# A change to a kernel

A Trainium2 kernel in Tile. Each change is traced through the code before it is run; then its result is given, and at the end why.

## The inputs

From the reference program:

~~~python
D_MODEL = 1024
BATCH = 1
SEQ = 1024
DEPTH = 2
N_MIXERS = 4
DN_ALPHA = (2.0 * DEPTH) ** 0.25
DN_BETA = (8.0 * DEPTH) ** -0.25
LN_EPS = 1e-5
GDN_HEADS = 8
GDN_DK = D_MODEL // GDN_HEADS
GDN_DV = D_MODEL // GDN_HEADS
GDN_CONV = 4
GDN_CHUNK = 64
RET_HEADS = 4
RET_DK = D_MODEL // RET_HEADS
RET_DV = 2 * D_MODEL // RET_HEADS
RET_CHUNK = 128
RET_ROPE_BASE = 10000.0
GMLP_CHUNK = 128
GMLP_WIDTH = 2 * D_MODEL
GMLP_GROUPS = 8
SB_HEADS = 16
SB_DH = D_MODEL // SB_HEADS
SB_BLOCK = 128
FFN_HIDDEN = ((8 * D_MODEL // 3 + 255) // 256) * 256
FFN_CONV = 3
kernel_name = 'hybrid_interleaved_gdn_ret_gmlp_sb_trunk'
F32 = jnp.float32
_drawn_inputs = setup_inputs
def setup_inputs(seed: int = 0) -> dict:
    key = jax.random.key(seed)
    ks = jax.random.split(key, 32)
    D, F = D_MODEL, FFN_HIDDEN
    def nrm(i, shape, scale):
        return jax.random.normal(ks[i], shape, F32) * scale
    gdn_qkv = 2 * GDN_HEADS * GDN_DK + GDN_HEADS * GDN_DV
    gdn_in = gdn_qkv + GDN_HEADS * GDN_DV + 2 * GDN_HEADS
    ret_in = 2 * RET_HEADS * RET_DK + 2 * RET_HEADS * RET_DV
    a_vals = jax.random.uniform(ks[14], (GDN_HEADS,), F32, 1.0, 16.0)
    dt = jnp.exp(jax.random.uniform(ks[15], (GDN_HEADS,), F32, math.log(1e-3), math.log(1e-1)))
    return {
        'x': nrm(0, (BATCH, SEQ, D), 1.0),
        'c': nrm(1, (BATCH, D), 1.0),
        'cond_w': nrm(2, (D, D), D ** -0.5),
        'cond_b': nrm(3, (D,), 0.01),
        'ada_w': nrm(4, (DEPTH, D, 6 * D), 0.1 * D ** -0.5),
        'ada_b': nrm(5, (DEPTH, 6 * D), 0.01),
        'ln_g': 1.0 + nrm(6, (DEPTH, 2, D), 0.02),
        'ln_b': nrm(7, (DEPTH, 2, D), 0.02),
        'ffn_up': nrm(8, (DEPTH, D, 2 * F), D ** -0.5),
        'ffn_conv_w': nrm(9, (DEPTH, FFN_CONV, F), FFN_CONV ** -0.5),
        'ffn_conv_b': nrm(10, (DEPTH, F), 0.01),
        'ffn_down': nrm(11, (DEPTH, F, D), DN_BETA * F ** -0.5),
        'gdn_w_in': nrm(12, (D, gdn_in), D ** -0.5),
        'gdn_conv_w': nrm(13, (GDN_CONV, gdn_qkv), GDN_CONV ** -0.5),
        'gdn_a_log': jnp.log(a_vals),
        'gdn_dt_bias': dt + jnp.log(-jnp.expm1(-dt)),
        'gdn_norm_w': 1.0 + nrm(16, (GDN_DV,), 0.02),
        'gdn_w_out': nrm(17, (GDN_HEADS * GDN_DV, D), DN_BETA * (GDN_HEADS * GDN_DV) ** -0.5),
        'ret_w_in': nrm(18, (D, ret_in), D ** -0.5),
        'ret_w_out': nrm(19, (RET_HEADS * RET_DV, D), DN_BETA * (RET_HEADS * RET_DV) ** -0.5),
        'gmlp_w_in': nrm(20, (D, 2 * GMLP_WIDTH), D ** -0.5),
        'gmlp_ln_g': 1.0 + nrm(21, (GMLP_WIDTH,), 0.02),
        'gmlp_ln_b': nrm(22, (GMLP_WIDTH,), 0.02),
        'gmlp_w_s': nrm(23, (GMLP_GROUPS, GMLP_CHUNK, GMLP_CHUNK), GMLP_CHUNK ** -0.5),
        'gmlp_b_s': 1.0 + nrm(24, (GMLP_GROUPS, GMLP_CHUNK), 0.01),
        'gmlp_w_out': nrm(25, (GMLP_WIDTH, D), DN_BETA * GMLP_WIDTH ** -0.5),
        'sb_w_in': nrm(26, (D, 3 * D), D ** -0.5),
        'sb_w_out': nrm(27, (D, D), DN_BETA * D ** -0.5),
    }
def setup_inputs(seed=0):
    import zlib
    import numpy as np
    out = dict(_drawn_inputs(seed))
    spreads = {}
    factors = {'cond_b': 32.393, 'ada_b': 4.77, 'ffn_conv_b': 8.0, 'gdn_norm_w': 22.961}
    for name, (base, spread) in spreads.items():
        noise = np.random.default_rng([zlib.crc32(name.encode()), seed]).standard_normal(out[name].shape)
        drawn = base * np.exp(spread * noise) if base else spread * noise
        out[name] = __import__('jax').numpy.asarray(drawn.astype(out[name].dtype))
    for name, factor in factors.items():
        out[name] = (out[name] * factor).astype(out[name].dtype)
    return out
~~~

## The kernel

This version passes the check below.

~~~python
import math
from contextlib import ExitStack, nullcontext
import numpy as np
import concourse.bass as bass
from concourse import mybir
from concourse._compat import with_exitstack
F32 = mybir.dt.float32
F32R = mybir.dt.float32r
AF = mybir.ActivationFunctionType
ALU = mybir.AluOpType
AX = mybir.AxisListType
P = 128
D = 1024
S = 1024
KT = D // P
HALF = 512
NCH = S // P
GH = 8
RH = 4
F = 2816
NF = F // P
ALPHA = 4.0 ** 0.25
LN_EPS = 1e-5
@with_exitstack
def trunk_kernel(ctx: ExitStack, tc, A):
    nc = tc.nc
    pe, act, dve, pool, sp = nc.tensor, nc.scalar, nc.vector, nc.gpsimd, nc.sync
    cp = ctx.enter_context(tc.tile_pool(name="cp", bufs=1))
    sb = ctx.enter_context(tc.tile_pool(name="sb", bufs=1))
    ps = ctx.enter_context(tc.tile_pool(name="ps", bufs=4, space=bass.MemoryType.PSUM))
    dr = ctx.enter_context(tc.tile_pool(name="dr", bufs=1, space=bass.MemoryType.DRAM))
    BUFS = {"hTa": 8, "hTb": 8, "qkv": 10, "aux": 8, "lane": 4, "cv": 4, "ada": 1,
            "wr": 2, "wh": 2, "wl": 2, "t2": 3, "sm": 14, "sm2": 6, "st": 8, "s8": 6, "S": 4, "qx": 3}
    def tl(tag, shape, dt=F32, name=None):
        return sb.tile(shape, dt, tag=tag, name=name or tag, bufs=BUFS[tag])
    def ct(name, shape, dt=F32):
        return cp.tile(shape, dt, tag=name, name=name)
    def acc_tile():
        return ps.tile([P, HALF], F32, tag="acc", name="acc", bufs=4)
    def mm_tile():
        return ps.tile([P, HALF], F32, tag="mm", name="mm", bufs=2)
    def sc_tile():
        return ps.tile([P, HALF], F32, tag="sc", name="sc", bufs=2)
    def acc4():
        return [acc_tile(), acc_tile(), acc_tile(), acc_tile()]
    def bc(ap, n):
        return ap.unsqueeze(2).to_broadcast([ap.shape[0], ap.shape[1], n])
    def bm(ap, n):
        return ap.unsqueeze(1).to_broadcast([ap.shape[0], n, ap.shape[1]])
    def v4(ap):
        return ap.rearrange("p (c f) -> p c f", f=P)
    def flat(ap):
        return ap.rearrange("p a b -> p (a b)")
    def hs(half):
        return slice(half * HALF, (half + 1) * HALF)
    xs = [dr.tile([S, D], F32, tag=f"xs{i}", name=f"xs{i}") for i in range(3)]
    oTd = [dr.tile([GH, P, S], F32, tag="oTd0", name="oTd0"),
           dr.tile([16, P, S], F32, tag="oTd1", name="oTd1")]
    def split(dst_h, dst_l, src):
        act.activation(dst_h, src, AF.Copy)
        dve.tensor_sub(dst_l, src, dst_h)
    def kn(ap):
        return ap.rearrange("p (k n) -> p k n", n=P)
    def load_w(src, tags=("wh", "wl")):
        wr = tl("wr", [P, D])
        sp.dma_start(wr, src)
        wh = tl(tags[0], [P, D], F32R, name="wh")
        wl = tl(tags[1], [P, D], F32R, name="wl")
        split(wh, wl, wr)
        return kn(wh), kn(wl)
    def mm3(acc, w, k, hl, first, last):
        wh, wl = w
        pe.matmul(acc, wl[:, k], hl[:, 0], start=first, stop=False)
        pe.matmul(acc, wh[:, k], hl[:, 1], start=False, stop=False)
        pe.matmul(acc, wh[:, k], hl[:, 0], start=False, stop=last)
    bg = []
    def bg_step(n=1):
        for _ in range(n):
            if bg:
                bg.pop(0)()
    def gemm_feat(src, hT_, step=True):
        w = load_w(src)
        accs = [acc_tile() for _ in hT_]
        for a, ht in zip(accs, hT_):
            for k in range(KT):
                mm3(a, w, k, ht[k], k == 0, k == KT - 1)
        if step:
            bg_step()
        return accs
    cT = ct("cT", [P, KT])
    sp.dma_start(cT, A["cT"])
    ones = ct("ones", [P, P])
    pool.memset(ones, 1.0)
    mhalf = ct("mhalf", [P, NCH])
    pool.memset(mhalf, -0.5)
    phalf = ct("phalf", [P, NCH])
    pool.memset(phalf, 0.5)
    def mv_unit(a, src, vec, k, tag="wr"):
        wr = tl(tag, [P, D], name="mvw")
        sp.dma_start(wr, src)
        if k == 0:
            dve.tensor_scalar(a, wr, vec[:, 0:1], None, ALU.mult)
        else:
            dve.scalar_tensor_tensor(a, wr, vec[:, k:k + 1], a, ALU.mult, ALU.add)
    def col_sum(a, n=KT):
        pt = mm_tile()
        for j in range(n):
            pe.matmul(pt[:, j:j + 1], a[:, j * P:(j + 1) * P], ones[:, 0:1], start=True, stop=True)
        return pt
    a0 = tl("qkv", [P, D], name="a0")
    for k in range(KT):
        mv_unit(a0, A["cond_w"][k * P:(k + 1) * P, :], cT, k, "qkv")
    vc = ct("vc", [P, VC["n"]])
    sp.dma_start(vc, A["vcols"])
    cst = ct("cst", [P, 5 * P])
    sp.dma_start(cst, A["cst"])
    ident, m_incl, m_low, m_a, m_b = [cst[:, i * P:(i + 1) * P] for i in range(5)]
    def vcol(name):
        a, n = VC[name]
        return vc[:, a:a + n]
    pt = col_sum(a0)
    e = ct("e", [P, KT])
    dve.tensor_add(e, pt[:, 0:KT], vcol("cond_b"))
    act.activation(e, e, AF.Silu)
    ada_b, ln_gc, ln_bc = vcol("ada_b"), vcol("ln_g"), vcol("ln_b")
    vecs = {}
    rows = {}
    def bias_cols(i, j):
        return ada_b[:, i * 48 + j * 8:i * 48 + j * 8 + 8]
    anchor = {}
    def after(key):
        return tc.issue_after(anchor[key].ins) if key in anchor else nullcontext()
    def row_load(src, key=None, eng=sp):
        t = tl("aux", [P, D], name="rowb")
        with after(key):
            eng.dma_start(t, src.to_broadcast([P, D]))
        return t
    def bg_ada(i, j, kind):
        box = {}
        def unit(nh, kp):
            if kp == 0:
                box["a"] = tl("ada", [P, HALF])
            a = box["a"]
            wr = tl("wr", [P, 2, HALF], name="mvw")
            c0 = j * D + nh * HALF
            sp.dma_start(wr, A["ada_w"][i, kp * 256:(kp + 1) * 256, c0:c0 + HALF].rearrange("(a p) n -> p a n", p=P))
            for kk in range(2):
                k = kp * 2 + kk
                if k == 0:
                    dve.tensor_scalar(a, wr[:, 0], e[:, 0:1], None, ALU.mult)
                else:
                    dve.scalar_tensor_tensor(a, wr[:, kk], e[:, k:k + 1], a, ALU.mult, ALU.add)
            if kp < KT // 2 - 1:
                return
            if kind == "col":
                if nh == 0:
                    vecs[i, j] = ct(f"v{i}{j}", [P, KT])
                gs = slice(4 * nh, 4 * nh + 4)
                v, b = vecs[i, j][:, gs], bias_cols(i, j)[:, gs]
                pt = col_sum(a, 4)[:, 0:4]
                if j in (1, 4):
                    dve.scalar_tensor_tensor(v, pt, 1.0, b, ALU.add, ALU.add)
                else:
                    dve.tensor_add(v, pt, b)
            else:
                if nh == 0:
                    rows[i, j] = row_load(A["ada_b"][i:i + 1, j * D:(j + 1) * D], ("x", i))
                g = rows[i, j][:, hs(nh)]
                pt = mm_tile()
                pe.matmul(pt, ones, a, start=True, stop=True)
                dve.scalar_tensor_tensor(g, pt, 1.0, g, ALU.add, ALU.add)
        for nh in range(2):
            for kp in range(KT // 2):
                bg.append(lambda nh=nh, kp=kp: unit(nh, kp))
    def fold(i, which, ln_idx):
        sh, sc = vecs[i, 3 * which], vecs[i, 1 + 3 * which]
        g = ln_gc[:, ln_idx * 8:ln_idx * 8 + 8]
        b = ln_bc[:, ln_idx * 8:ln_idx * 8 + 8]
        scale = ct(f"fs{i}{which}", [P, KT])
        shift = ct(f"fh{i}{which}", [P, KT])
        dve.tensor_mul(scale, sc, g)
        dve.tensor_mul(shift, sc, b)
        dve.tensor_add(shift, shift, sh)
        return scale, shift
    def build_one(tag, xts, scale, shift, f):
        pt = mm_tile()
        for t in range(4):
            pe.transpose(pt[:, t * P:(t + 1) * P], xts[t][:, f * P:(f + 1) * P], ident)
        tmp = tl("t2", [P, HALF])
        dve.tensor_scalar(tmp, pt, scale[:, f:f + 1], shift[:, f:f + 1], ALU.mult, ALU.add)
        ht = tl(tag, [P, 2, HALF], F32R)
        split(ht[:, 0], ht[:, 1], tmp)
        return ht
    def build_hT(tag, xts, scale, shift, fr=range(KT)):
        return [build_one(tag, xts, scale, shift, f) for f in fr]
    def load_row(src, half, t, key=None, tag="lane"):
        xt = tl(tag, [P, D], name="xt")
        r0 = half * HALF + t * P
        with after(key):
            sp.dma_start(xt, src[r0:r0 + P, :])
        return xt
    def load_rows(src, half):
        return [load_row(src, half, t) for t in range(4)]
    def proj_ln(half, nk, get_hl, wsrc, xsrc, G, key=None, final=None, hooks=(), per=2, tag="lane"):
        hooks = list(hooks)
        xts = []
        loads = [lambda t=t: xts.append(load_row(xsrc, half, t, key, tag[:4].strip("0"))) for t in range(4)]
        if tag == "lane":
            hooks = hooks + loads
        else:
            hooks = [h for p in zip(loads, hooks[:4]) for h in p] + hooks[4:] if hooks else loads
        stats = [tl("st", [P, 2, 6]) for _ in range(4)]
        def mmt(acc, t, hl, w, kk, first, last):
            sl = slice(t * P, (t + 1) * P)
            wh, wl = w
            ns = slice(kk * 4, kk * 4 + 4)
            pe.matmul(acc, hl[:, 1, sl], wh[:, ns], start=first, stop=False)
            pe.matmul(acc, hl[:, 0, sl], wl[:, ns], start=False, stop=False)
            pe.matmul(acc, hl[:, 0, sl], wh[:, ns], start=False, stop=last)
        for nh in range(2):
            accs = acc4()
            tail = []
            for kp in range(nk // 2):
                w = load_w(wsrc[nh, kp])
                for kk in range(2):
                    k = kp * 2 + kk
                    hl = get_hl(half, k)
                    if kp >= nk // 2 - 2:
                        tail.append((hl, w, kk))
                        continue
                    for t in range(4):
                        mmt(accs[t], t, hl, w, kk, k == 0, False)
                bg_step()
                for _ in range(per):
                    if hooks:
                        hooks.pop(0)()
            if nh == 0:
                while len(xts) < 4:
                    hooks.pop(0)()
            for t in range(4):
                for n, (hl, w, kk) in enumerate(tail):
                    mmt(accs[t], t, hl, w, kk, False, n == 3)
                tmp = tl("t2", [P, HALF])
                dve.tensor_mul(tmp, accs[t], G[:, hs(nh)])
                xv = xts[t][:, hs(nh)]
                dve.scalar_tensor_tensor(xv, xv, ALPHA, tmp, ALU.mult, ALU.add)
                dve.bn_stats(stats[t][:, nh], xv)
                if nh == 1:
                    xt = xts[t]
                    mv = tl("s8", [P, 4], name="mv")
                    dve.bn_aggr(mv[:, 0:2], stats[t])
                    dve.tensor_scalar(mv[:, 2:3], mv[:, 1:2], LN_EPS, None, ALU.add)
                    pool.tensor_tensor(mv[:, 3:4], mv[:, 2:3], mhalf[:, 0:1], ALU.pow)
                    if final is None:
                        dve.tensor_scalar(xt, xt, mv[:, 0:1], mv[:, 3:4], ALU.subtract, ALU.mult)
                    else:
                        (gB, bB), dst = final
                        r0 = half * HALF + t * P
                        for h2 in range(2):
                            dve.scalar_tensor_tensor(xt[:, hs(h2)], xt[:, hs(h2)], mv[:, 0:1], gB[:, hs(h2)],
                                                     ALU.subtract, ALU.mult)
                            dve.scalar_tensor_tensor(xt[:, hs(h2)], xt[:, hs(h2)], mv[:, 3:4], bB[:, hs(h2)],
                                                     ALU.mult, ALU.add)
                            sp.dma_start(dst[r0:r0 + P, hs(h2)], xt[:, hs(h2)])
        while hooks:
            hooks.pop(0)()
        return xts
    def ln_store(half, t, xts, gB, bB, dst, key):
        xt = xts[t]
        r0 = half * HALF + t * P
        pool.tensor_tensor(xt, xt, gB, ALU.mult)
        pool.tensor_tensor(xt, xt, bB, ALU.add)
        anchor[key] = pool.dma_start(dst[r0:r0 + P, :], xt)
    def ln_hooks(half, xts, tag, vecs2, out, gB, bB, dst, key):
        def build(f):
            out.append(build_one(tag, xts, *vecs2(), f))
        return ([lambda f=f: build(f) for f in range(KT)]
                + [lambda t=t: ln_store(half, t, xts, gB, bB, dst, key) for t in range(4)])
    xin = A["x"]
    gdn_cw = vcol("gdn_conv")
    norm_w = vcol("norm_w")
    def conv_half(tile_idx, acc, half, o, prev):
        raw = tl("cv", [P, 516], name="raw")
        if half == 0:
            pool.memset(raw[:, 0:3], 0.0)
        else:
            pool.tensor_copy(raw[:, 0:3], prev[:, HALF:HALF + 3])
        act.activation(raw[:, 3:515], acc, AF.Copy)
        w = gdn_cw[:, tile_idx * 4:tile_idx * 4 + 4]
        oh = o[:, hs(half)]
        act.activation(oh, acc, AF.Copy, scale=w[:, 3:4])
        for j in range(1, 4):
            dve.scalar_tensor_tensor(oh, raw[:, 3 - j:515 - j], w[:, 3 - j:4 - j], oh, ALU.mult, ALU.add)
        act.activation(oh, oh, AF.Silu)
        return raw
    feats = {}
    def conv_tile(ti):
        accs = gemm_feat(A["gdn_wqkv"][ti], hT)
        o = tl("qkv", [P, S], name="qkv")
        r = conv_half(ti, accs[0], 0, o, None)
        conv_half(ti, accs[1], 1, o, r)
        feats[ti] = o
    sc1 = ct("v01", [P, KT])
    sh1 = ct("v00", [P, KT])
    hT = [[], []]
    xt0 = None
    ws = None
    accs0 = None
    first = [None, GH, GH + 1, 0]
    for g in range(2):
        a1 = tl("qkv", [P, D], name="a1")
        for k in range(KT):
            mv_unit(a1, A["ada0"][g, k], e, k, "qkv")
        if g == 0:
            xt0 = load_rows(xin, 0)
            ws = []
            for n, ti in enumerate(first):
                src = A["gdn_wab"] if ti is None else A["gdn_wqkv"][ti]
                ws.append(load_w(src, ("wh", "wl") if n < 2 else ("aux", "aux")))
            accs0 = acc4()
        pt = col_sum(a1)
        gs = slice(4 * g, 4 * g + 4)
        dve.scalar_tensor_tensor(sc1[:, gs], pt[:, 0:4], 1.0, bias_cols(0, 1)[:, gs], ALU.add, ALU.add)
        dve.tensor_add(sh1[:, gs], pt[:, 4:8], bias_cols(0, 0)[:, gs])
        hT[0] += build_hT("hTa", xt0, sc1, sh1, range(4 * g, 4 * g + 4))
        for k in range(4 * g, 4 * g + 4):
            for n in range(4):
                mm3(accs0[n], ws[n], k, hT[0][k], k == 0, k == KT - 1)
    hT[1] = build_hT("hTb", load_rows(xin, 1), sc1, sh1)
    abh = []
    prevs = {}
    for half in range(2):
        for n, ti in enumerate(first):
            if half == 0:
                acc = accs0[n]
            else:
                acc = acc_tile()
                for k in range(KT):
                    mm3(acc, ws[n], k, hT[1][k], k == 0, k == KT - 1)
            if ti is None:
                t = tl("cv", [P, 516], name="ab")
                act.activation(t[:, 0:HALF], acc, AF.Copy)
                abh.append(t)
            else:
                if half == 0:
                    feats[ti] = tl("qkv", [P, S], name="qkv")
                prevs[ti] = conv_half(ti, acc, half, feats[ti], prevs.get(ti))
    dtb = ct("dtb", [P, GH])
    sp.dma_start(dtb, A["gdn_dt_bias"].to_broadcast([P, GH]))
    nea = ct("nea", [P, GH])
    sp.dma_start(nea, A["gdn_a_log"].to_broadcast([P, GH]))
    m_lowr = ct("m_lowr", [P, P], F32R)
    act.activation(m_lowr, m_low, AF.Copy)
    def c64(name, dt=F32):
        return ct(name, [P, NCH, GH], dt)
    g64 = c64("g64")
    beta = c64("beta")
    for q4 in range(2):
        pt = mm_tile()
        for c in range(4):
            pe.transpose(pt[:, c * P:(c + 1) * P], abh[q4][:, c * P:(c + 1) * P], ident)
        pv = v4(pt)
        cs = slice(q4 * 4, (q4 + 1) * 4)
        dve.tensor_tensor(g64[:, cs], pv[:, :, 0:GH], bm(dtb, 4), ALU.add)
        act.activation(beta[:, cs], pv[:, :, GH:2 * GH], AF.Sigmoid)
    sp1 = c64("sp1")
    dve.tensor_scalar(sp1, g64, -1.0, None, ALU.mult)
    dve.tensor_tensor(sp1, sp1, g64, ALU.min)
    act.activation(sp1, sp1, AF.Exp)
    act.activation(nea, nea, AF.Exp)
    act.activation(sp1, sp1, AF.Ln, bias=1.0)
    dve.tensor_scalar(g64, g64, 0.0, None, ALU.max)
    dve.tensor_add(g64, g64, sp1)
    dve.tensor_scalar(nea, nea, -1.0, None, ALU.mult)
    dve.tensor_tensor(g64, g64, bm(nea, NCH), ALU.mult)
    g2d = flat(g64)
    pt = mm_tile()
    pe.matmul(pt[:, 0:64], m_incl, g2d, start=True, stop=True)
    pe.matmul(pt[:, 64:128], m_low, g2d, start=True, stop=True)
    pe.matmul(pt[:, 128:192], ones, g2d, start=True, stop=True)
    eg = ct("eg", [P, 3, NCH, GH])
    act.activation(eg.rearrange("p a c h -> p (a c h)"), pt[:, 0:192], AF.Exp)
    egc, edl, egl = eg[:, 0], eg[:, 1], eg[:, 2]
    negc = c64("negc")
    dve.tensor_scalar(negc, egc, -1.0, None, ALU.mult)
    gh64 = c64("gh64", F32R)
    dve.tensor_copy(gh64, g64)
    gl64 = c64("gl64", F32R)
    dve.tensor_sub(gl64, g64, gh64)
    def ssq4(src, dst):
        sq = tl("t2", [P, HALF])
        act.activation(sq, src, AF.Square)
        dve.tensor_reduce(dst, v4(sq), AX.X, ALU.add)
    def trans4(src, q4):
        pt = mm_tile()
        for c in range(4):
            n = q4 * 4 + c
            pe.transpose(pt[:, c * P:(c + 1) * P], src[:, n * P:(n + 1) * P], ident)
        return pt
    U, DT, vr, R = {}, {}, {}, {}
    cj, ir = {}, {}
    RTX = {}
    def q4s(q4):
        return slice(q4 * 4, (q4 + 1) * 4)
    def decay(h):
        gmh = tl("lane", [P, NCH, P], F32R, name="gmh")
        pool.tensor_tensor(gmh, bm(m_incl, NCH), bc(gh64[:, :, h], P), ALU.mult)
        gml = tl("lane", [P, NCH, P], F32R, name="gml")
        pool.tensor_tensor(gml, bm(m_incl, NCH), bc(gl64[:, :, h], P), ALU.mult)
        return gmh, gml
    def decay_exp(dst, gm):
        for q4 in range(2):
            pt = mm_tile()
            pe.matmul(pt, m_lowr, gm[1][:, q4s(q4)], start=True, stop=False)
            pe.matmul(pt, m_lowr, gm[0][:, q4s(q4)], start=False, stop=True)
            act.activation(dst[:, q4s(q4)], v4(pt), AF.Exp)
    def t_path(heads):
        X = tl("lane", [P, 32, 32], name="X")
        pool.memset(X[:, :, 16:32], 0.0)
        for hh, h in enumerate(heads):
            kf = feats[GH + h]
            sk = tl("sm", [P, NCH], name="sk")
            for q4 in range(2):
                ssq4(trans4(kf, q4), sk[:, q4s(q4)])
            dve.tensor_scalar(sk, sk, 1e-6, None, ALU.add)
            cj[h] = tl("sm", [P, NCH], name="cj")
            dve.reciprocal(cj[h], sk)
            dve.tensor_tensor(cj[h], cj[h], beta[:, :, h], ALU.mult)
            ir[h] = tl("sm", [P, NCH], name="ir")
            pool.tensor_tensor(ir[h], sk, phalf, ALU.pow)
            gm = decay(h)
            D0 = tl("lane", [P, NCH, P], name="D0")
            decay_exp(D0, gm)
            U[h] = tl("aux", [P, NCH, P], name="U")
            for q4 in range(2):
                pt = mm_tile()
                for c in range(4):
                    n = q4 * 4 + c
                    ks = kf[:, n * P:(n + 1) * P]
                    pe.matmul(pt[:, c * P:(c + 1) * P], ks, ks, start=True, stop=True)
                for c in range(4):
                    n = q4 * 4 + c
                    dve.scalar_tensor_tensor(U[h][:, n], pt[:, c * P:(c + 1) * P], cj[h][:, n:n + 1],
                                             D0[:, n], ALU.mult, ALU.mult)
            for b in range(4):
                bs = slice(32 * b, 32 * b + 32)
                act.activation(X[bs, :, hh * 8:hh * 8 + 8].rearrange("p i c -> p c i"), U[h][bs, :, bs], AF.Copy)
        Y = tl("lane", [P, 32, 32], name="Y")
        dve.transpose(flat(Y), flat(X))
        T = tl("lane", [P, 32, 32], name="T")
        pool.memset(T, 0.0)
        pool.memset(flat(T)[:, 0:1024:33], 1.0)
        tmp = tl("lane", [P, 32, 32], name="tmpl")
        for j in range(31):
            ni, nj = 31 - j, j + 1
            tv = flat(tmp)[:, 0:ni * nj].rearrange("p (i j) -> p i j", j=nj)
            pool.tensor_tensor(tv, bc(Y[:, j + 1:, j], nj), bm(T[:, j, 0:nj], ni), ALU.mult)
            ts_ = T[:, j + 1:, 0:nj]
            pool.tensor_tensor(ts_, ts_, tv, ALU.subtract)
        RX = tl("lane", [P, 32, 32], name="RX")
        dve.transpose(flat(RX), flat(T))
        TP = tl("lane", [P, 32, 32], name="TP")
        act.activation(TP, T.rearrange("p i j -> p j i"), AF.Copy)
        TX = tl("lane", [P, 32, 32], name="TX")
        dve.transpose(flat(TX), flat(TP))
        RTX[heads] = (RX, TX)
    def merge(heads):
        RX, TX = RTX[heads]
        T0 = tl("lane", [P, 2, NCH, 64], name="T0")
        for hh, h in enumerate(heads):
            q, kf, v = feats[h], feats[GH + h], feats[2 * GH + h]
            vr[h] = tl("aux", [P, NCH, P], name="vr")
            for q4 in range(2):
                dve.tensor_tensor(vr[h][:, q4s(q4)], v4(trans4(v, q4)), bc(ir[h][:, q4s(q4)], P), ALU.mult)
            Rh = R[h] = v4(v)
            Th = T0[:, hh]
            pool.memset(Rh, 0.0)
            pool.memset(Th[0:32, :, 32:64], 0.0)
            ch = slice(hh * 8, hh * 8 + 8)
            for b in range(4):
                bs = slice(32 * b, 32 * b + 32)
                act.activation(Rh[bs, :, bs], RX[bs, :, ch].rearrange("p i c -> p c i"), AF.Copy)
                if b < 3:
                    cs = slice(32, 64) if b == 1 else slice(0, 32)
                    act.activation(Th[bs, :, cs], TX[bs, :, ch].rearrange("p i c -> p c i"), AF.Copy)
            Uh = U[h]
            pa, pb = mm_tile(), mm_tile()
            xa = tl("t2", [P, HALF], name="xa")
            for o in (0, 64):
                lo, hi = slice(o, o + 32), slice(o + 32, o + 64)
                for n in range(NCH):
                    pe.matmul(pa[hi, 32 * n:32 * n + 32], Uh[lo, n, hi], Th[lo, n, 0:32], start=True, stop=True)
                act.activation(xa[hi, 0:256], pa[hi, 0:256], AF.Copy)
                for n in range(NCH):
                    xc = xa[hi, 32 * n:32 * n + 32]
                    pe.matmul(pb[lo, 32 * n:32 * n + 32], xc, Rh[hi, n, hi], start=True, stop=True)
                    if o == 0:
                        pe.matmul(pb[hi, 256 + 32 * n:288 + 32 * n], Rh[hi, n, hi], xc, start=True, stop=True)
                dve.tensor_scalar(Rh[lo, :, hi], pb[lo, 0:256].rearrange("p (c f) -> p c f", f=32), -1.0, None,
                                  ALU.mult)
                if o == 0:
                    dve.tensor_scalar(Th[hi, :, 0:32], pb[hi, 256:512].rearrange("p (c f) -> p c f", f=32), -1.0,
                                      None, ALU.mult)
            lo, hi = slice(0, 64), slice(64, 128)
            pa, pb = mm_tile(), mm_tile()
            xb = tl("t2", [P, HALF], name="xb")
            for n in range(NCH):
                pe.matmul(pa[hi, 64 * n:64 * n + 64], Uh[lo, n, hi], Th[lo, n], start=True, stop=True)
            act.activation(xb[hi], pa[hi], AF.Copy)
            for n in range(NCH):
                pe.matmul(pb[lo, 64 * n:64 * n + 64], xb[hi, 64 * n:64 * n + 64], Rh[hi, n, hi], start=True, stop=True)
            dve.tensor_scalar(Rh[lo, :, hi], pb[lo].rearrange("p (c f) -> p c f", f=64), -1.0, None, ALU.mult)
        for h in heads:
            q, kf = feats[h], feats[GH + h]
            DT[h] = tl("aux", [P, NCH, P], name="DT")
            decay_exp(DT[h], decay(h))
            pool.tensor_tensor(DT[h], DT[h], bm(m_incl, NCH), ALU.mult)
            kd = U[h]
            for q4 in range(2):
                dve.tensor_tensor(kd[:, q4s(q4)], v4(trans4(kf, q4)), bc(edl[:, q4s(q4), h], P), ALU.mult)
            for q4 in range(2):
                pt = mm_tile()
                for c in range(4):
                    n = q4 * 4 + c
                    sl = slice(n * P, (n + 1) * P)
                    pe.matmul(pt[:, c * P:(c + 1) * P], kf[:, sl], q[:, sl], start=True, stop=True)
                dve.tensor_tensor(DT[h][:, q4s(q4)], DT[h][:, q4s(q4)], v4(pt), ALU.mult)
    def scan(heads):
        St = {h: None for h in heads}
        for n in range(NCH):
            for h in heads:
                q, kf = feats[h], feats[GH + h]
                sl = slice(n * P, (n + 1) * P)
                pc = sc_tile()
                p1, p2, p3, p4 = [pc[:, i * P:(i + 1) * P] for i in range(4)]
                if n == 0:
                    u = vr[h][:, 0]
                else:
                    pe.matmul(p1, kf[:, sl], St[h], start=True, stop=True)
                    pe.matmul(p4, q[:, sl], St[h], start=True, stop=True)
                    u = tl("S", [P, P], name="u")
                    dve.scalar_tensor_tensor(u, p1, negc[:, n, h:h + 1], vr[h][:, n], ALU.mult, ALU.add)
                    act.activation(vr[h][:, n], p4, AF.Copy, scale=egc[:, n, h:h + 1])
                pe.matmul(p2, R[h][:, n], u, start=True, stop=True)
                w = tl("S", [P, P], name="w")
                act.activation(w, p2, AF.Copy, scale=cj[h][:, n:n + 1])
                if n < NCH - 1:
                    pe.matmul(p1, U[h][:, n], w, start=True, stop=True)
                pe.matmul(p3, DT[h][:, n], w, start=True, stop=True)
                if n < NCH - 1:
                    if h == heads[0]:
                        Sp = tl("qx", [P, 2, P], name="Sp")
                    Sn = Sp[:, h - heads[0]]
                    if n == 0:
                        dve.tensor_copy(Sn, p1)
                    else:
                        dve.scalar_tensor_tensor(Sn, St[h], egl[:, n, h:h + 1], p1, ALU.mult, ALU.add)
                    St[h] = Sn
                if n == 0:
                    act.activation(vr[h][:, n], p3, AF.Copy)
                else:
                    dve.tensor_add(vr[h][:, n], vr[h][:, n], p3)
        for h in heads:
            q = feats[h]
            sq_ = tl("sm2", [P, NCH], name="sq_")
            so = tl("sm2", [P, NCH], name="so")
            for q4 in range(2):
                pt = sc_tile()
                for c in range(4):
                    n = q4 * 4 + c
                    pe.transpose(pt[:, c * P:(c + 1) * P], q[:, n * P:(n + 1) * P], ident)
                d = DT[h][:, q4s(q4)]
                act.activation(d, v4(pt), AF.Square)
                dve.tensor_reduce(sq_[:, q4s(q4)], d, AX.X, ALU.add)
                act.activation(d, vr[h][:, q4s(q4)], AF.Square)
                dve.tensor_reduce(so[:, q4s(q4)], d, AX.X, ALU.add)
            dve.tensor_scalar(sq_, sq_, 1e-6, float(P), ALU.add, ALU.mult)
            rq = tl("sm2", [P, NCH], name="rq")
            pool.tensor_tensor(rq, sq_, mhalf, ALU.pow)
            dve.tensor_tensor(so, so, rq, ALU.mult)
            dve.tensor_tensor(so, so, rq, ALU.mult)
            dve.tensor_scalar(so, so, 1.0 / P, 1e-6, ALU.mult, ALU.add)
            pool.tensor_tensor(so, so, mhalf, ALU.pow)
            dve.tensor_tensor(so, so, rq, ALU.mult)
            dve.tensor_tensor(vr[h], vr[h], bc(so, P), ALU.mult)
            for q4 in range(2):
                pt = sc_tile()
                for c in range(4):
                    pe.transpose(pt[:, c * P:(c + 1) * P], vr[h][:, q4 * 4 + c], ident)
                d = DT[h][:, q4s(q4)]
                act.activation(d, v4(pt), AF.Copy)
                act.dma_start(oTd[0][h, :, hs(q4)], flat(d))
    bg_ada(0, 4, "col")
    bg_ada(0, 3, "col")
    def kg(heads):
        for h in heads:
            if GH + h not in feats:
                conv_tile(GH + h)
    def qvg(heads):
        for h in heads:
            if h not in feats:
                conv_tile(h)
            conv_tile(2 * GH + h)
    pairs = [(2 * p, 2 * p + 1) for p in range(GH // 2)]
    kg(pairs[0])
    t_path(pairs[0])
    qvg(pairs[0])
    for p, heads in enumerate(pairs):
        merge(heads)
        scan(heads)
        if p + 1 < len(pairs):
            kg(pairs[p + 1])
            t_path(pairs[p + 1])
            qvg(pairs[p + 1])
    def gate_phase(units, mixer, n, norm, tags):
        raws = []
        for k in range(n):
            accs = gemm_feat(units[k], hT)
            gs = []
            for hf in range(2):
                cv = tl("cv", [P, 516], name="sg")
                act.activation(cv[:, 0:HALF], accs[hf], AF.Silu)
                gs.append(cv)
            raw = tl(tags[k], [P, S], name="raw")
            anchor["x", mixer] = sp.dma_start(raw, oTd[mixer][k])
            for hf in range(2):
                rv, gv = raw[:, hs(hf)], gs[hf][:, 0:HALF]
                if norm is not None:
                    dve.scalar_tensor_tensor(rv, rv, norm, gv, ALU.mult, ALU.mult)
                else:
                    dve.tensor_tensor(rv, rv, gv, ALU.mult)
            raws.append(raw)
        return raws
    def out_hl(raws):
        def get(half, k):
            hl = tl("hTb", [P, 2, HALF], F32R, name="hl")
            split(hl[:, 0], hl[:, 1], raws[k][:, hs(half)])
            return hl
        return get
    def layer_tail(i, raws, nk, wout, xsrc, x_mid, x_out, ln_next, final):
        G1 = rows[i, 2]
        gB = row_load(A["ln_g"][2 * i:2 * i + 1, :], ("x", i))
        bB = row_load(A["ln_b"][2 * i:2 * i + 1, :], ("x", i))
        sc2, sh2 = fold(i, 1, 2 * i)
        get = out_hl(raws)
        hTs = [[], []]
        xts = proj_ln(0, nk, get, wout, xsrc, G1, ("x", i), tag="aux" if nk == GH else "lane")
        hooks = ln_hooks(0, xts, "hTa", lambda: (sc2, sh2), hTs[0], gB, bB, x_mid, ("mid", i))
        xts = proj_ln(1, nk, get, wout, xsrc, G1, ("x", i), hooks=hooks, tag="lane0" if nk == GH else "lane")
        hooks = ln_hooks(1, xts, "hTa", lambda: (sc2, sh2), hTs[1], gB, bB, x_mid, ("mid", i))
        bg_ada(i, 5, "row")
        if i == 0:
            for j in (1, 0, 4, 3):
                bg_ada(1, j, "col")
        hist = cp.tile([P, NF, 2], F32, tag="ffn_hist", name=f"ffn_hist{i}", bufs=1)
        pool.memset(hist, 0.0)
        cw = vcol(f"ffn_conv{i}")
        cb = vcol(f"ffn_convb{i}")
        outs = [[], []]
        gb2 = []
        for half in range(2):
            acts = []
            for f in range(NF):
                pg, = gemm_feat(A["ffn_up"][i, 2 * f], [hTs[half]], f % 2 == 0)
                pu, = gemm_feat(A["ffn_up"][i, 2 * f + 1], [hTs[half]], f % 2 == 1 or half == 0)
                g = tl("cv", [P, 516], name="g")
                o = tl("cv", [P, 516], name="o")[:, 0:HALF]
                pool.tensor_copy(g[:, 0:2], hist[:, f])
                act.activation(g[:, 2:514], pg, AF.Copy)
                if half == 0:
                    pool.tensor_copy(hist[:, f], g[:, 512:514])
                w = cw[:, 3 * f:3 * f + 3]
                dve.tensor_scalar(o, g[:, 2:514], w[:, 2:3], None, ALU.mult)
                dve.scalar_tensor_tensor(o, g[:, 1:513], w[:, 1:2], o, ALU.mult, ALU.add)
                dve.scalar_tensor_tensor(o, g[:, 0:512], w[:, 0:1], o, ALU.mult, ALU.add)
                act.activation(o, o, AF.Silu, bias=cb[:, f:f + 1])
                dve.tensor_mul(o, o, pu)
                tag = "qkv" if f < 10 else ("aux" if f < 14 else "hTb")
                a = tl(tag, [P, 2, HALF], F32R, name="act")
                split(a[:, 0], a[:, 1], o)
                acts.append(a)
            if half == 0:
                def gbl():
                    for nm in ("ln_g", "ln_b"):
                        gb2.append(row_load(A[nm][2 * i + 1:2 * i + 2, :], ("mid", i), pool))
                hooks.append(gbl)
            xts = proj_ln(half, NF, lambda hf, k: acts[k], A["ffn_down"][i], x_mid, rows[i, 5], None,
                          (gb2, x_out) if final else None, hooks)
            hooks = []
            if not final:
                hooks = ln_hooks(half, xts, "hTa" if half == 0 else "hTb", ln_next, outs[half],
                                 gb2[0], gb2[1], x_out, ("out", i))
                if half == 1:
                    for h in hooks:
                        h()
        return outs
    bg_ada(0, 2, "row")
    raws = gate_phase(A["gdn_wz"], 0, GH, norm_w, ["qkv"] * GH)
    fbox = {}
    def next0():
        if not fbox:
            while bg:
                bg_step()
            fbox["f"] = fold(1, 0, 1)
        return fbox["f"]
    hT = layer_tail(0, raws, GH, A["gdn_wout"], xin, xs[0], xs[1], next0, False)
    dx = tl("lane", [P, 2, RH * P], name="dx")
    with after(("out", 0)):
        pool.dma_start(dx, A["dx"])
    dmask, xiB = dx[:, 0], dx[:, 1]
    zeta = vcol("zeta")
    gamma_c = [float(np.exp(np.float32(P) * np.log(np.float32(1.0) - np.float32(2.0) ** np.float32(-5.0 - h))))
               for h in range(RH)]
    cos = tl("aux", [P, S], name="cos")
    with after(("out", 0)):
        pool.dma_start(cos, A["cosT"])
    sin = tl("aux", [P, S], name="sin")
    with after(("out", 0)):
        pool.dma_start(sin, A["sinT"])
    def rope(u0, tag):
        accs = [gemm_feat(A["ret_wqk"][u0 + j], hT) for j in range(2)]
        o1 = tl(tag, [P, S], name="o1")
        o2 = tl(tag, [P, S], name="o2")
        for hf in range(2):
            t = []
            for j in range(2):
                cv = tl("cv", [P, 516], name="rt")
                act.activation(cv[:, 0:HALF], accs[j][hf], AF.Copy)
                t.append(cv[:, 0:HALF])
            bd = [tl("cv", [P, 516], name="bd")[:, 0:HALF] for _ in range(2)]
            a1, a2 = o1[:, hs(hf)], o2[:, hs(hf)]
            dve.tensor_mul(a1, t[0], cos[:, hs(hf)])
            pool.tensor_tensor(bd[0], t[1], sin[:, hs(hf)], ALU.mult)
            dve.tensor_mul(a2, t[0], sin[:, hs(hf)])
            pool.tensor_tensor(bd[1], t[1], cos[:, hs(hf)], ALU.mult)
            dve.tensor_sub(a1, a1, bd[0])
            dve.tensor_add(a2, a2, bd[1])
        return o1, o2
    def ret_v(h, half):
        accs = acc4()
        for kp in range(4):
            wh, wl = load_w(A["ret_wv"][h, kp])
            for kk in range(2):
                kt = kp * 2 + kk
                hl = hT[half][kt]
                ns = slice(kk * 4, kk * 4 + 4)
                for t in range(4):
                    ts_ = slice(t * P, (t + 1) * P)
                    pe.matmul(accs[t], hl[:, 1, ts_], wh[:, ns], start=(kt == 0), stop=False)
                    pe.matmul(accs[t], hl[:, 0, ts_], wl[:, ns], start=False, stop=False)
                    pe.matmul(accs[t], hl[:, 0, ts_], wh[:, ns], start=False, stop=(kt == KT - 1))
            bg_step()
        out = []
        for t2 in range(2):
            vv = tl("qkv", [P, 2, HALF], name="vv")
            for t in range(2):
                act.activation(vv[:, t], accs[t2 * 2 + t], AF.Copy)
            out.append(vv)
        return out
    def ret_inner(h, q, k, vt):
        St = None
        for n in range(NCH):
            sl = slice(n * P, (n + 1) * P)
            v = vt[n // 2][:, n % 2]
            vhl = tl("lane", [P, 2, HALF], F32R, name="vhl")
            split(vhl[:, 0], vhl[:, 1], v)
            p1 = mm_tile()
            for j in range(2):
                pe.matmul(p1[:, 0:P], k[j][:, sl], q[j][:, sl], start=(j == 0), stop=(j == 1))
            sT = tl("S", [P, P], name="sT")
            dve.tensor_mul(sT, p1[:, 0:P], dmask[:, h * P:(h + 1) * P])
            sThl = tl("qx", [P, 2, P], F32R, name="sThl")
            split(sThl[:, 0], sThl[:, 1], sT)
            if n > 0:
                qx = tl("qx", [P, 2, P])
                for j in range(2):
                    pool.tensor_tensor(qx[:, j], q[j][:, sl], xiB[:, h * P:(h + 1) * P], ALU.mult)
            if n < NCH - 1:
                pk = mm_tile()
                for j in range(2):
                    pe.transpose(pk[:, j * P:(j + 1) * P], k[j][:, sl], ident)
                kz = tl("qx", [P, 2, P], name="kz")
                act.activation(flat(kz), pk[:, 0:2 * P], AF.Copy, scale=zeta[:, h:h + 1])
                kzhl = tl("t2", [P, 2, 2, P], F32R, name="kzhl")
                split(kzhl[:, 0], kzhl[:, 1], kz)
                Sn = tl("lane", [P, 2, HALF], name="Sr")
                for j in range(2):
                    p2 = sc_tile()
                    pe.matmul(p2, kzhl[:, 1, j], vhl[:, 0], start=True, stop=False)
                    pe.matmul(p2, kzhl[:, 0, j], vhl[:, 1], start=False, stop=False)
                    pe.matmul(p2, kzhl[:, 0, j], vhl[:, 0], start=False, stop=True)
                    if n == 0:
                        dve.tensor_copy(Sn[:, j], p2)
                    else:
                        dve.scalar_tensor_tensor(Sn[:, j], St[:, j], gamma_c[h], p2, ALU.mult, ALU.add)
            po = sc_tile()
            pe.matmul(po, sThl[:, 1], vhl[:, 0], start=True, stop=False)
            pe.matmul(po, sThl[:, 0], vhl[:, 1], start=False, stop=False)
            pe.matmul(po, sThl[:, 0], vhl[:, 0], start=False, stop=(n == 0))
            if n > 0:
                for j in range(2):
                    pe.matmul(po, qx[:, j], St[:, j], start=False, stop=(j == 1))
            if n < NCH - 1:
                St = Sn
            st = tl("st", [P, 2, 6], name="rst")
            dve.bn_stats(st[:, 0], po)
            mv = tl("s8", [P, 4], name="mv")
            dve.bn_aggr(mv[:, 0:2], st[:, 0])
            dve.tensor_scalar(mv[:, 2:3], mv[:, 1:2], 1e-6, None, ALU.add)
            pool.tensor_tensor(mv[:, 3:4], mv[:, 2:3], mhalf[:, 0:1], ALU.pow)
            on = tl("t2", [P, HALF], name="on")
            dve.tensor_scalar(on, po, mv[:, 0:1], mv[:, 3:4], ALU.subtract, ALU.mult)
            pt = mm_tile()
            for j in range(4):
                pe.transpose(pt[:, j * P:(j + 1) * P], on[:, j * P:(j + 1) * P], ident)
            ot = tl("t2", [P, HALF], name="ot")
            act.activation(ot, pt, AF.Copy)
            act.dma_start(oTd[1][4 * h:4 * h + 4, :, sl].rearrange("j p t -> p j t"), v4(ot))
    v00 = ret_v(0, 0)
    for h in range(RH):
        if h == 0:
            va = v00
        else:
            va = None
        q = rope(2 * h, "aux")
        k = rope(8 + 2 * h, "aux")
        if va is None:
            va = ret_v(h, 0)
        vb = ret_v(h, 1)
        ret_inner(h, q, k, va + vb)
    bg_ada(1, 2, "row")
    raws = gate_phase(A["ret_wg"], 1, 16, None, ["qkv"] * 10 + ["aux"] * 4 + ["hTb"] * 2)
    layer_tail(1, raws, 16, A["ret_wout"], xs[1], xs[2], A["out"], None, True)
_PARTS = [("cond_b", 8), ("ada_b", 96), ("ln_g", 32), ("ln_b", 32), ("gdn_conv", 96), ("norm_w", 1),
          ("ffn_conv0", 3 * NF), ("ffn_conv1", 3 * NF), ("ffn_convb0", NF), ("ffn_convb1", NF), ("zeta", RH)]
VC = {}
_at = 0
for _n, _w in _PARTS:
    VC[_n] = (_at, _w)
    _at += _w
VC["n"] = _at
def _units(w):
    k, n = w.shape
    return w.reshape(k // P, P, n // P, P).transpose(2, 1, 0, 3).reshape(n // P, P, (k // P) * P)
def _kunits(w):
    k, n = w.shape
    return w.reshape(k // 256, 2, P, n // HALF, HALF).transpose(3, 0, 2, 1, 4).reshape(n // HALF, k // 256, P, 1024)
def _cols(v):
    return v.reshape(-1, P).T
def _constants():
    f = np.float32
    i = np.arange(P)
    ma = np.zeros((P, P), f)
    for s in (0, 64):
        ma[s:s + 32, s + 32:s + 64] = 1
    mb = np.zeros((P, P), f)
    mb[0:64, 64:128] = 1
    c = {"cst": np.concatenate([np.eye(P, dtype=f), (i[None, :] >= i[:, None]).astype(f),
                                (i[:, None] > i[None, :]).astype(f), ma, mb], axis=1)}
    lg = np.log(f(1.0) - np.power(f(2.0), f(-5.0) - np.arange(RH, dtype=f))).astype(f)
    idx = np.arange(P, dtype=f)
    rel = idx[None, :] - idx[:, None]
    dm = [np.where(rel >= 0, np.exp(np.maximum(rel, 0) * lg[h]), 0).astype(f) * f(1 / 16) for h in range(RH)]
    zeta = (np.exp((P - 1.0 - idx)[:, None] * lg[None, :]) / 16).astype(f)
    xi = np.exp((idx + 1.0)[None, :] * lg[:, None]).astype(f).reshape(1, RH * P)
    c["dx"] = np.concatenate(dm + [np.broadcast_to(xi, (P, RH * P))], axis=1).reshape(P, 2, RH * P)
    inv = np.power(f(10000.0), -np.linspace(0.0, 1.0, P, dtype=f)).astype(f)
    ang = (np.arange(S, dtype=f)[None, :] * inv[:, None]).astype(f)
    c["cosT"] = np.cos(ang.astype(np.float64)).astype(f)
    c["sinT"] = np.sin(ang.astype(np.float64)).astype(f)
    return c, zeta
def _layout(i):
    o, zeta = _constants()
    o["x"] = i["x"].reshape(S, D)
    o["cT"] = _cols(i["c"].reshape(D))
    o["cond_w"] = i["cond_w"]
    o["ada_w"] = i["ada_w"]
    o["ada_b"] = i["ada_b"]
    o["ln_g"] = i["ln_g"].reshape(4, D)
    o["ln_b"] = i["ln_b"].reshape(4, D)
    a0 = i["ada_w"][0]
    o["ada0"] = np.stack([np.concatenate([a0[:, D + g * HALF:D + (g + 1) * HALF], a0[:, g * HALF:(g + 1) * HALF]],
                                         axis=1).reshape(KT, P, D) for g in range(2)])
    vec = {"cond_b": _cols(i["cond_b"]), "ada_b": _cols(i["ada_b"].reshape(-1)),
           "ln_g": _cols(i["ln_g"].reshape(-1)), "ln_b": _cols(i["ln_b"].reshape(-1)),
           "gdn_conv": i["gdn_conv_w"].reshape(4, 24, P).transpose(2, 1, 0).reshape(P, 96),
           "norm_w": i["gdn_norm_w"].reshape(P, 1), "zeta": zeta}
    for l in range(2):
        vec[f"ffn_conv{l}"] = i["ffn_conv_w"][l].reshape(3, NF, P).transpose(2, 1, 0).reshape(P, NF * 3)
        vec[f"ffn_convb{l}"] = _cols(i["ffn_conv_b"][l])
    o["vcols"] = np.concatenate([vec[n] for n, _ in _PARTS], axis=1)
    up = i["ffn_up"]
    o["ffn_up"] = np.stack([np.stack([_units(up[l][:, :F]), _units(up[l][:, F:])], 1).reshape(2 * NF, P, D)
                            for l in range(2)])
    o["ffn_down"] = np.stack([_kunits(i["ffn_down"][l]) for l in range(2)])
    w = i["gdn_w_in"]
    o["gdn_wqkv"] = _units(w[:, 0:3072])
    o["gdn_wz"] = _units(w[:, 3072:4096])
    wab = np.zeros((D, P), w.dtype)
    wab[:, 0:16] = w[:, 4096:4112]
    o["gdn_wab"] = _units(wab)[0]
    o["gdn_a_log"] = i["gdn_a_log"].reshape(1, GH)
    o["gdn_dt_bias"] = i["gdn_dt_bias"].reshape(1, GH)
    o["gdn_wout"] = _kunits(i["gdn_w_out"])
    w = i["ret_w_in"]
    o["ret_wqk"] = _units(w[:, 0:2048])
    o["ret_wv"] = _kunits(w[:, 2048:4096])
    o["ret_wg"] = _units(w[:, 4096:6144])
    o["ret_wout"] = _kunits(i["ret_w_out"])
    return o
def kernel(**inputs):
    import concourse.bacc as _bacc
    import concourse.tile as _tile
    from concourse.bass_utils import run_bass_kernel_spmd as _run
    nc = _bacc.Bacc("TRN2", target_bir_lowering=False, num_devices=1)
    arrays, A = {}, {}
    for name, a in _layout({k: np.asarray(v) for k, v in inputs.items()}).items():
        a = np.ascontiguousarray(a)
        arrays[f"in_{name}"] = a
        A[name] = nc.dram_tensor(f"in_{name}", a.shape, mybir.dt.from_np(a.dtype), kind="ExternalInput").ap()
    A["out"] = nc.dram_tensor("out_0_dram", (S, D), F32, kind="ExternalOutput").ap()
    with _tile.TileContext(nc) as tc:
        trunk_kernel(tc, A)
    r = _run(nc, [arrays], core_ids=[0])
    return r.results[0]["out_0_dram"].reshape(1, S, D)
~~~

## The check

Each version is built for the chip and then run in the instruction-level simulator with its race detector on. The run must end, and the outputs must be finite and agree with the reference within bounds. A version can fail by a data race, a semaphore race, a deadlock, NaN or inf, wrong values, a read of memory that it has not written, or a refusal by the build. The simulator fills memory that was never written with NaN and refuses most reads of bytes that still belong to an earlier tile. Tile gives a tile its slot at its first write; tiles of one tag take their slots in the order in which the code first writes them, while other ready work may be reordered; a deadlock over slots is found when the kernel is built.

## Change 1, to the kernel above

~~~diff
--- before.py
+++ after.py
@@ -102,8 +102,8 @@
             dve.tensor_scalar(a, wr, vec[:, 0:1], None, ALU.mult)
         else:
             dve.scalar_tensor_tensor(a, wr, vec[:, k:k + 1], a, ALU.mult, ALU.add)
-    def col_sum(a, n=KT):
-        pt = mm_tile()
+    def col_sum(a, n=KT, tile=None):
+        pt = (tile or mm_tile)()
         for j in range(n):
             pe.matmul(pt[:, j:j + 1], a[:, j * P:(j + 1) * P], ones[:, 0:1], start=True, stop=True)
         return pt
@@ -157,7 +157,7 @@
                     vecs[i, j] = ct(f"v{i}{j}", [P, KT])
                 gs = slice(4 * nh, 4 * nh + 4)
                 v, b = vecs[i, j][:, gs], bias_cols(i, j)[:, gs]
-                pt = col_sum(a, 4)[:, 0:4]
+                pt = col_sum(a, 4, acc_tile)[:, 0:4]
                 if j in (1, 4):
                     dve.scalar_tensor_tensor(v, pt, 1.0, b, ALU.add, ALU.add)
                 else:
@@ -166,7 +166,7 @@
                 if nh == 0:
                     rows[i, j] = row_load(A["ada_b"][i:i + 1, j * D:(j + 1) * D], ("x", i))
                 g = rows[i, j][:, hs(nh)]
-                pt = mm_tile()
+                pt = acc_tile()
                 pe.matmul(pt, ones, a, start=True, stop=True)
                 dve.scalar_tensor_tensor(g, pt, 1.0, g, ALU.add, ALU.add)
         for nh in range(2):
~~~

### Trace

1. Hunks.
- Hunk 1: `col_sum` gains `tile=None`. Callers without it (`col_sum(a0)`, `col_sum(a1)`) stay on "mm".
- Hunk 2: the "col" end of a `bg_ada` unit (kp=3) takes `pt` from tag "acc" (PSUM, bufs=4) instead of "mm" (bufs=2).
- Hunk 3: the same move for the "row" end.
- Shapes stay [128,512] fp32, one bank each. PSUM stays at 4+2+2 = 8 banks.

2. Operands. TensorE writes PSUM and VectorE reads one PSUM input, as before. Each matmul has `start=True, stop=True`, and the read covers only written columns (`[:, 0:4]`, or all 512). Legality and first writes close.

3. The new question: is an "acc" slot free, or able to become free, when `pt` is first written? A slot is released once all accessors of a tile finish. `pt` is written inside `bg_step`, so what matters is how many acc tiles are already written there and have readers that depend on something written after `pt`. Each `bg_ada` queues 8 units, and positions 4 and 8 allocate `pt`. Call sites: `gemm_feat`, `proj_ln`, `ret_v`, `next0`.

4. GDN phase. (0,4) and (0,3) queue 16 units. Of 24 tiles, `first` already covers GH, GH+1 and 0, leaving 21 `conv_tile` calls, which drain the queue. At each step 2 accs are open and `pt` is the third. Earlier tiles' readers do not need `pt`. With 4 slots this closes.

5. Gate phase 0. `bg_ada(0, 2, "row")` queues 8 units, and 8 `gemm_feat` calls pop them all: again 2 accs plus `pt`. The queue is empty during both `proj_ln` calls with nk=GH.

6. `layer_tail(0)`. (0,5) plus four col groups gives 40 units.
- Half 0: the `pg` step runs for even f (11 times). The `pu` step `f % 2 == 1 or half == 0` runs always (22 times). Total 33, with at most pg, pu and `pt` live, which fits.
- 7 units remain: numbers 34..40, belonging to (1,3): nh=0 kp=1,2,3 and nh=1 kp=0..3.

7. Next comes `proj_ln(0, NF, ..., A["ffn_down"][0], ...)`, with nk//2 = 11.
- `accs = acc4()`.
- kp=0: `mmt(accs[t], ...)` for t=0..3 first-writes all four tiles, so all 4 slots are held. `bg_step()` pops unit 34.
- kp=1 pops unit 35.
- kp=2 pops unit 36 = (nh=0, kp=3), so `col_sum(a, 4, acc_tile)` needs a fifth acc slot.
- kp=6 pops unit 40, a sixth acc tile, still in nh=0.

8. Does that wait close a cycle, or merely delay `pt`? The four accs release after `dve.tensor_mul(tmp, accs[t], G...)`, which follows the tail matmuls of kp=9,10. Those matmuls write accs[t], already first-written, so the tag order on "acc" does not hold them behind `pt`, and other ready work may be reordered. A cycle needs a path from `pt` to the remaining weights.

9. Follow the tags.
- Tile "ada" has bufs=1. `a` of nh=0 is read by `pt`'s matmuls, so it stays held while `pt` waits.
- Unit 37 (popped at kp=3) allocates a new "ada" tile, first written by `dve.tensor_scalar(a, wr[:, 0], e[:, 0:1], ...)`. It waits for that one slot.
- Its `wr = tl("wr", [P, 2, HALF], name="mvw")` is loaded by DMA and holds one of 2 "wr" slots until that read.

10. Order of first writes on "wr": load3, mvw37, load4, mvw38, load5.
- load3 is split and released.
- mvw37 takes a slot and sticks.
- load4 takes the other slot, is split and released.
- mvw38 takes that slot. Its readers `scalar_tensor_tensor(a, wr[:, kk], ..., a, ...)` need the new `a`, so it sticks too.
- load5 must be first written after mvw38 and finds both slots held.

11. The cycle: load5 waits for a "wr" slot; mvw37/38 wait for the "ada" slot; that waits for `pt`'s matmuls; `pt` waits for an "acc" slot; accs[0..3] wait for the kp=5..10 matmuls; those wait for load5. In the original, `pt` came from "mm", whose tiles (`build_one`) free without depending on the accs, so `a` was released.

12. Remaining sites.
- `next0` finds the queue empty by then.
- `ret_v` runs with an empty queue.
- Gate phase 1 pops its 8 units with 2 accs plus `pt`.
- `layer_tail(1)` pops its 8 units in the FFN up loop.
None of these adds a fault.

13. Weighing. The slot cycle at the layer 0, half 0 down projection follows from tag counts and first-write order, so it holds on every schedule. A deadlock over slots is found when the kernel is built, before any value is computed. The forecast is a deadlock.

Verdict before the run: it deadlocks (chance of passing: 4 in 100).

### Result

The version deadlocked.

~~~text
DeadlockException: Deadlock detected!
Tile ffn_hist1_18191 (needed by I-18192, InstMemset from kernel.py::656) is waiting for a slot of tag 'ffn_hist' of pool 'cp' (bufs=1); all of that tag's slots are held by ffn_hist0_6655.
Tile ada_8702 (needed by I-8705, InstTensorScalarPtr from kernel.py::150) is waiting for a slot of tag 'ada' (without tag= or offset=, a tile's tag is its name) of pool 'sb' (bufs=1); all of that tag's slots are held by ada_8477.
Tile acc_8646 (needed by I-8647, InstMatmult from kernel.py::108) is waiting for a slot of tag 'acc' (without tag= or offset=, a tile's tag is its name) of pool 'ps' (bufs=4); all of that tag's slots are held by acc_8499, acc_8500, acc_8501, acc_8502.
Tile wr_8767 (needed by I-8768, InstDMACopy from kernel.py::66) is waiting for a slot of tag 'wr' (without tag= or offset=, a tile's tag is its name) of pool 'sb' (bufs=2); all of that tag's slots are held by mvw_8703, mvw_8757.
Tile xt_11308 (needed by I-11309, InstDMACopy from kernel.py::200) is waiting for a slot of tag 'lane' of pool 'sb' (bufs=4); all of that tag's slots are held by xt_8851, xt_8883, xt_8885, xt_8917.
If the tiles on a line above must be live at the same time, raise bufs= for their tag or give some of them another tag.
  line 922, in kernel: with _tile.TileContext(nc) as tc:
~~~

## Trying a fix

Steps 7 to 11 found it: acc_8646 waits behind acc_8499 to acc_8502, ada_8702 behind ada_8477, and wr_8767 behind mvw_8703 and mvw_8757. A repair can keep unit ends off "acc" wherever `acc4()` is open, including `ret_v` and `next0`; the caller of `bg_step` knows that.

~~~diff
--- before.py
+++ after.py
@@ -75,8 +75,8 @@
         pe.matmul(acc, wh[:, k], hl[:, 0], start=False, stop=last)
     bg = []
-    def bg_step(n=1):
+    def bg_step(n=1, tile=acc_tile):
         for _ in range(n):
             if bg:
-                bg.pop(0)()
+                bg.pop(0)(tile)
     def gemm_feat(src, hT_, step=True):
         w = load_w(src)
@@ -138,5 +138,5 @@
     def bg_ada(i, j, kind):
         box = {}
-        def unit(nh, kp):
+        def unit(nh, kp, tile):
             if kp == 0:
                 box["a"] = tl("ada", [P, HALF])
@@ -158,5 +158,5 @@
                 gs = slice(4 * nh, 4 * nh + 4)
                 v, b = vecs[i, j][:, gs], bias_cols(i, j)[:, gs]
-                pt = col_sum(a, 4, acc_tile)[:, 0:4]
+                pt = col_sum(a, 4, tile)[:, 0:4]
                 if j in (1, 4):
                     dve.scalar_tensor_tensor(v, pt, 1.0, b, ALU.add, ALU.add)
@@ -167,10 +167,10 @@
                     rows[i, j] = row_load(A["ada_b"][i:i + 1, j * D:(j + 1) * D], ("x", i))
                 g = rows[i, j][:, hs(nh)]
-                pt = acc_tile()
+                pt = tile()
                 pe.matmul(pt, ones, a, start=True, stop=True)
                 dve.scalar_tensor_tensor(g, pt, 1.0, g, ALU.add, ALU.add)
         for nh in range(2):
             for kp in range(KT // 2):
-                bg.append(lambda nh=nh, kp=kp: unit(nh, kp))
+                bg.append(lambda tile, nh=nh, kp=kp: unit(nh, kp, tile))
     def fold(i, which, ln_idx):
         sh, sc = vecs[i, 3 * which], vecs[i, 1 + 3 * which]
@@ -231,5 +231,5 @@
                     for t in range(4):
                         mmt(accs[t], t, hl, w, kk, k == 0, False)
-                bg_step()
+                bg_step(tile=mm_tile)
                 for _ in range(per):
                     if hooks:
@@ -701,5 +701,5 @@
         if not fbox:
             while bg:
-                bg_step()
+                bg_step(tile=mm_tile)
             fbox["f"] = fold(1, 0, 1)
         return fbox["f"]
@@ -750,5 +750,5 @@
                     pe.matmul(accs[t], hl[:, 0, ts_], wl[:, ns], start=False, stop=False)
                     pe.matmul(accs[t], hl[:, 0, ts_], wh[:, ns], start=False, stop=(kt == KT - 1))
-            bg_step()
+            bg_step(tile=mm_tile)
         out = []
         for t2 in range(2):
~~~

Units 36 and 40 take "mm" again, as in the passing kernel, so `a` is released and the "wr" tiles drain. Unit ends popped in `gemm_feat` keep "acc", where at most two tiles of the current step stand open and earlier readers never need `pt`. PSUM stays at 8 banks. The remaining risk is an unseen wait between "acc" and "aux" or "qkv" in the GDN and gate phases; those releases depend only on earlier code, so it weighs little. Chance of passing: 93 in 100.

The patched version passed the check.

The passing run confirms that the patch cures the fault. It was not run on a chip. Two of 20 unit ends, numbers 36 and 40, return to "mm"; the other 18 stay on "acc". The text before the patch has the repair cover `ret_v` and `next0`; by the pop counts the queue is empty at both, so those two hunks change nothing that runs. No other place needs mending.

## Why change 1 failed

The deciding rule is Tile's slot rule, which the trace applies and the message restates: tiles of one tag that are live together cannot exceed its `bufs`. A further tile of that tag is safe only if some holder can finish without it. Before the change, `pt` took a slot of "mm", whose holders finish without the four accumulators of `proj_ln`, so `a` and then the "wr" slots were released.

On a chip. The build stops while the instructions are being ordered, so no program exists and nothing reaches a chip.

The trace in hindsight. Steps 6, 7 and 9 to 11 decided it and hold: the pop count places units 36 and 40 inside the down projection, and the tags "ada" and "wr" turn the wait for a fifth slot into a cycle. The result settles step 8's question: it is a cycle and not a delay. The first run stopped at the stall, so it did not test the sites in step 12; the patched version, which passed, includes them.

To carry over. When a tile made inside a deferred work queue moves to another pool tag, count the queue pops to find each site where it is allocated, and count that tag's slots already held there. Where none is free, follow what waits on the new tile, through direct reads and through every tag whose slots stay held meanwhile, to see whether the holders still need any of it.
